# A change to a kernel

A Trainium2 kernel in Tile. Each change is traced through the code before it is run; then its result is given, and at the end why.

## The inputs

From the reference program:

~~~python
D_MODEL = 2048
BATCH = 1
SEQ = 256
DEPTH = 2
PLE_DIM = 256
MIX_WIDTH = D_MODEL
NSA_HEADS = 16
NSA_KV_HEADS = 4
NSA_WIDTH = MIX_WIDTH // 2
NSA_HEAD_DIM = NSA_WIDTH // NSA_HEADS
NSA_KV_WIDTH = NSA_KV_HEADS * NSA_HEAD_DIM
CMP_LEN = 32
CMP_STRIDE = 16
SLC_BLOCK = 64
N_SELECT = 16
WINDOW = 512
Q_BLOCK = 128
LRU_WIDTH = MIX_WIDTH // 4
LRU_BLOCKS = 8
LRU_BLOCK_DIM = LRU_WIDTH // LRU_BLOCKS
CONV_WIDTH = 4
LRU_C = 8.0
GLA_WIDTH = MIX_WIDTH // 4
GLA_HEADS = 4
GLA_HEAD_DIM = GLA_WIDTH // GLA_HEADS
GLA_GATE_RANK = 16
GLA_GATE_TAU = 16.0
GLA_CHUNK = 64
D_FF = 4 * D_MODEL
EPS = 1e-6
NEG_INF = -1e30
IN_SIZES = (NSA_WIDTH, 6 * NSA_KV_WIDTH, 3 * NSA_HEADS,
            LRU_WIDTH, LRU_WIDTH,
            GLA_WIDTH, GLA_WIDTH, GLA_WIDTH, GLA_WIDTH, GLA_GATE_RANK)
D_IN = NSA_WIDTH + 6 * NSA_KV_WIDTH + 3 * NSA_HEADS + 2 * LRU_WIDTH + 4 * GLA_WIDTH + GLA_GATE_RANK
kernel_name = 'hybrid_nsa_rglru_gla_trunk'
~~~

The reference program's inputs, by name, type and shape:

~~~text
x: float32 [1, 256, 2048]
p: float32 [2, 1, 256, 256]
norm_mix_pre: float32 [2, 2048]
w_in: float32 [2, 2048, 5696]
nsa_cmp_w: float32 [2, 2, 2048, 64]
nsa_cmp_pe: float32 [2, 2, 32, 64]
lru_conv_w: float32 [2, 4, 512]
lru_conv_b: float32 [2, 512]
lru_wa: float32 [2, 8, 64, 64]
lru_ba: float32 [2, 512]
lru_wi: float32 [2, 8, 64, 64]
lru_bi: float32 [2, 512]
lru_lambda: float32 [2, 512]
gla_w_gate2: float32 [2, 16, 512]
gla_b_gate: float32 [2, 512]
gla_norm: float32 [2, 512]
w_out: float32 [2, 2048, 2048]
norm_mix_post: float32 [2, 2048]
norm_mlp_pre: float32 [2, 2048]
w_up: float32 [2, 2048, 8192]
w_down: float32 [2, 8192, 2048]
norm_mlp_post: float32 [2, 2048]
w_ple_gate: float32 [2, 2048, 2048]
w_ple: float32 [2, 256, 2048]
~~~

## The kernel

This version passes the check below.

~~~python
import math
from contextlib import ExitStack
import numpy as np
import concourse.bass as bass
import concourse.tile as tile
from concourse import mybir
from concourse._compat import with_exitstack
F32 = mybir.dt.float32
F32R = mybir.dt.float32r
U32 = mybir.dt.uint32
AF = mybir.ActivationFunctionType
ALU = mybir.AluOpType
AX = mybir.AxisListType
PSUM = bass.MemoryType.PSUM
P = 128
D = 2048
T = 256
DIN = 5696
DFF = 8192
NH = 16
PLE = 256
EPS = 1e-6
NEG = -1e30
Q0, KC0, VC0, KS0, VS0, KW0, VW0 = 0, 1024, 1280, 1536, 1792, 2048, 2304
G0, LX0, LY0, GQ0, GK0, GV0, GR0, Z0 = 2560, 2608, 3120, 3632, 4144, 4656, 5168, 5680
NBUF = 8
GRP = 4
NU = 24
NT2 = 9
NRAW = 4
RATE = 1.02
C_D, C_DC, C_SL, C_SLC, C_RV, C_GM, C_SM = 0, 256, 288, 352, 384, 386, 514
C_II = 770
C_ID = C_END = 834
def consts():
    c = np.zeros((P, C_END + P), np.float32)
    p = np.arange(P)
    slope = np.exp2(np.float32(-8.0) * np.arange(1, NH + 1, dtype=np.float32) / np.float32(NH)).astype(np.float32)
    c[:, C_ID:C_ID + P] = np.eye(P)
    c[:, C_II:C_II + 64] = np.concatenate([np.eye(64), np.eye(64)])
    c[:, C_D:C_D + 128] = p[None, :] - p[:, None] - 128
    c[:, C_D + 128:C_D + 256] = np.where(p[None, :] <= p[:, None], p[None, :] - p[:, None], NEG)
    for hf in range(2):
        t = p + 128 * hf
        d = t[:, None] - (16 * np.arange(15)[None, :] + 31)
        c[:, C_DC + 16 * hf:C_DC + 16 * hf + 15] = np.where(d >= 0, -d, NEG)
        c[:, C_DC + 16 * hf + 15] = 2 * NEG
        c[:, C_RV + hf] = (t >= 31)
    for cc in range(2):
        for f in range(4):
            for hf in range(2):
                for x in range(2):
                    sl = slope[8 * cc + 2 * f + x]
                    c[:, C_SL + (cc * 4 + f) * 8 + hf * 4 + x * 2:C_SL + (cc * 4 + f) * 8 + hf * 4 + x * 2 + 2] = sl
                    c[:, C_SLC + cc * 16 + hf * 8 + f * 2 + x] = sl
    c[:, C_GM:C_GM + P] = (p[:, None] <= p[None, :]) & (p[:, None] // 64 == p[None, :] // 64)
    c[:, C_SM:C_SM + 256] = (np.arange(256) % 64 != 0)[None, :]
    return c, slope
class Unit:
    def __init__(self, dmas, gz=None):
        self.dmas, self.gz = dmas, gz
class UT:
    def __init__(self, hi, lo):
        self.hi = [t.rearrange("p (k t) -> p k t", k=4) for t in hi]
        self.lo = [t.rearrange("p (k t) -> p k t", k=4) for t in lo]
    def get(self, kt, t0=0, t1=T):
        return self.hi[kt // 4][:, kt % 4, t0:t1], self.lo[kt // 4][:, kt % 4, t0:t1]
class UW:
    def __init__(self, units):
        self.raw = units
        self.u = [t.rearrange("p (k x t) -> p k x t", k=2, x=2) for t in units]
    def get(self, kt, t0=0, t1=T):
        u = self.u[kt // 2][:, kt % 2]
        return u[:, 0, t0:t1], u[:, 1, t0:t1]
    def both(self, kt):
        return self.raw[kt // 2][:, (kt % 2) * 512:(kt % 2) * 512 + 512]
class Trunk:
    def __init__(self, ctx, tc, a, depth, dbg=None):
        self.tc, self.nc, self.a, self.depth, self.dbg = tc, tc.nc, a, depth, dbg
        self.n = 0
        pool = lambda name, **k: ctx.enter_context(tc.tile_pool(name=name, bufs=1, **k))
        self.sb = pool("sb")
        self.ps = pool("ps", space=PSUM)
        self.cst()
        self.stream = []
        self.loaded = []
        self.bg = []
        self.nrm = [None, None]
        self.par = []
        self.credit = 0.0
    def nm(self, s):
        self.n += 1
        return f"{s}{self.n}"
    def st(self, shape, tag, bufs, dt=F32):
        return self.sb.tile(shape, dt, tag=tag, bufs=bufs, name=self.nm(tag))
    def unit(self, dt=F32):
        return self.st([P, 1024], "u", NU, dt)
    def t2(self, dt=F32):
        return self.st([P, 512], "t2", NT2, dt)
    def sm(self, w=8):
        return self.st([P, w], f"sm{w}", 16 if w <= 8 else 8)
    def acc(self):
        return self.ps.tile([P, 512], F32, tag="acc", bufs=4, name=self.nm("acc"))
    def sc(self):
        return self.ps.tile([P, 512], F32, tag="sc", bufs=2, name=self.nm("sc"))
    def tr(self):
        return self.ps.tile([P, 512], F32, tag="tr", bufs=2, name=self.nm("tr"))
    def dma(self, dst, src):
        self.nc.sync.dma_start(dst, src)
    def split(self, hi, lo, src):
        self.nc.scalar.copy(hi, src)
        self.nc.vector.tensor_sub(lo, src, hi.bitcast(F32))
    def tt(self, out, a, b, op=ALU.mult):
        self.nc.vector.tensor_tensor(out, a, b, op=op)
    def stt(self, out, a, s, b, op0=ALU.mult, op1=ALU.add):
        self.nc.vector.scalar_tensor_tensor(out, a, s, b, op0=op0, op1=op1)
    def ts(self, out, a, s1, s2=None, op0=ALU.mult, op1=ALU.add):
        if s2 is None:
            self.nc.vector.tensor_scalar(out, a, s1, None, op0=op0)
        else:
            self.nc.vector.tensor_scalar(out, a, s1, s2, op0=op0, op1=op1)
    def actf(self, out, a, f, **k):
        self.nc.scalar.activation(out, a, f, **k)
    def mm(self, out, l, r, start, stop):
        self.nc.tensor.matmul(out, l, r, start=start, stop=stop, skip_group_check=True)
    def cst(self):
        nc = self.nc
        self.c = self.sb.tile([P, C_END], F32, name="cst")
        self.id_ = self.sb.tile([P, P], F32, name="ident")
        self.dma(self.id_, self.a["cst"][:, C_ID:C_ID + P])
        self.ident = self.id_
        for _ in range(2):
            self.mm(self.sc(), self.id_, self.id_[:, None, :].to_broadcast([P, 4, P]), True, True)
        self.mhalf = self.sb.tile([P, 8], F32, name="mhalf")
        nc.gpsimd.memset(self.mhalf, -0.5)
    def cst2(self):
        nc, c = self.nc, self.c
        self.dma(c, self.a["cst"][:, 0:C_END])
        self.vc = self.sb.tile([P, 4, 2, 64], F32, name="vcmp")
        nc.gpsimd.memset(self.vc, 0.0)
    def ensure(self, i):
        nc = self.nc
        while len(self.loaded) <= min(i, len(self.stream) - 1):
            u = self.stream[len(self.loaded)]
            raw = self.st([P, 1024], "raw", NRAW)
            hi = self.st([P, 1024], "hi", NBUF, F32R)
            lo = self.st([P, 1024], "lo", NBUF, F32R)
            for dst, src in u.dmas:
                self.dma(dst(raw), src)
            if u.gz is None:
                self.split(hi, lo, raw)
            else:
                hv, lv = (x[:, 0:640].rearrange("p (k n) -> p k n", k=2) for x in (hi, lo))
                if u.gz[1] == 0:
                    self.gz = self.unit()
                    gzr = self.gz.rearrange("p (k n) -> p k n", k=16)
                    for o, c, n in ((0, Z0, 16), (16, G0, 48)):
                        self.dma(gzr[:, :, o:o + n],
                                 self.a["w_in"][u.gz[0]][:, c:c + n].rearrange("(k p) n -> p k n", p=P))
                gz = self.gz[:, u.gz[1] * 128:u.gz[1] * 128 + 128].rearrange("p (k n) -> p k n", k=2)
                self.split(hv[:, :, 0:256], lv[:, :, 0:256], raw[:, 0:512].rearrange("p (k n) -> p k n", k=2))
                self.split(hv[:, :, 256:320], lv[:, :, 256:320], gz)
            self.loaded.append((hi, lo))
    def pump(self, us):
        self.credit = min(self.credit + us * RATE, 4.0)
        while self.credit > 0 and self.bg:
            g = self.bg[0]
            try:
                self.credit -= next(g)
                if len(self.bg) > 1 and g in self.par:
                    self.bg.append(self.bg.pop(0))
            except StopIteration:
                self.bg.pop(0)
        if not self.bg:
            self.credit = 0.0
    def drain(self, gen):
        while gen in self.bg:
            try:
                next(self.bg[0])
            except StopIteration:
                self.bg.pop(0)
    def form_a(self, base, nu, k0, ut, evac, grp=1, kpu=2, w=512, ring=None):
        accs = [(ring or self.acc)() for _ in range(2)]
        self.ensure(base)
        for g in range(0, nu, grp):
            us = range(g, min(nu, g + grp))
            for hf in range(2):
                for u in us:
                    self.ensure(base + u)
                    hi, lo = self.loaded[base + u]
                    for k in range(kpu):
                        kt = k0 + kpu * u + k
                        uh, ul = ut.get(kt, hf * 128, hf * 128 + 128)
                        wh, wl = hi[:, k * w:k * w + w], lo[:, k * w:k * w + w]
                        last = u == nu - 1 and k == kpu - 1
                        o = accs[hf][:, 0:w]
                        self.mm(o, uh, wh, u == 0 and k == 0, False)
                        self.mm(o, uh, wl, False, False)
                        self.mm(o, ul, wh, False, last)
                    if hf:
                        self.ensure(base + u + NBUF)
                    self.pump(0.72 * kpu * w / 1024)
                if g + grp >= nu:
                    evac(hf, accs[hf])
    def banks(self, which):
        if which == "acc":
            return [self.acc() for _ in range(4)]
        return [self.sc(), self.sc(), self.tr(), self.tr()]
    def form_b(self, base, nu, ut, evac, w=256, which=None, dst=None):
        nf, kpu = w // 128, 1024 // w
        accs = [self.acc() for _ in range(nf)] if which is None else self.banks(which)
        self.ensure(base)
        for u in range(nu):
            self.ensure(base + u)
            hi, lo = self.loaded[base + u]
            for x in range(2):
                for f in range(nf):
                    o = accs[f]
                    for k in range(kpu):
                        kt = kpu * u + k
                        sl = slice(k * w + f * 128, k * w + f * 128 + 128)
                        last = u == nu - 1 and k == kpu - 1
                        if x == 0:
                            self.mm(o, hi[:, sl], ut.both(kt), u == 0 and k == 0, False)
                        else:
                            self.mm(o[:, 0:T], lo[:, sl], ut.get(kt)[0], False, last)
            self.ensure(base + u + NBUF)
            self.pump(1.4)
        for b in range(nf // 2):
            t = self.t2() if dst is None else dst
            for f in range(2):
                o, s = accs[2 * b + f], t[:, f * 256:f * 256 + 256]
                self.nc.scalar.copy(s, o[:, T:2 * T])
                self.tt(s, o[:, 0:T], s, ALU.add)
            if evac:
                evac(b, t)
    def var(self, ss, out, eps=EPS):
        s = self.sm()
        self.nc.vector.reduce_sum(s[:, 0:1], ss, axis=AX.X)
        self.ts(out, s[:, 0:1], 1.0 / D, eps)
    def rstd(self, ss, eps=EPS, keep=None):
        s = self.sm() if keep is None else keep
        self.var(ss, s[:, 0:1], eps)
        self.nc.gpsimd.tensor_tensor(s[:, 1:2], s[:, 0:1], self.mhalf[:, 0:1], op=ALU.pow)
        return s[:, 1:2]
    def sumsq(self, src, dst):
        j = self.t2()
        self.actf(j, src, AF.Square, accum_out=dst)
    def to_t(self, src, n, hf, ut):
        b = self.tr()
        for k in range(4):
            self.nc.tensor.transpose(b[:, k * 128:k * 128 + 128], src[:, k * 128:k * 128 + 128], self.ident)
        bv = b.rearrange("p (k t) -> p k t", k=4)
        sl = slice(hf * 128, hf * 128 + 128)
        for x in range(2):
            u = ut.u[2 * n + x]
            self.split(u[:, :, 0, sl], u[:, :, 1, sl], bv[:, 2 * x:2 * x + 2])
    def new_ut(self, n=8):
        return UW([self.unit(F32R) for _ in range(n)])
    def gain(self, name, i):
        g = [self.unit(), self.unit()]
        for k in range(2):
            self.dma(g[k], self.a[name][i, k * 1024:k * 1024 + 1024].partition_broadcast(P))
        return g
    @staticmethod
    def col(units, n):
        return units[n // 2][:, (n % 2) * 512:(n % 2) * 512 + 512]
    def pre_norm(self, hf, hg, ss, ut):
        self.nrm[hf] = self.st([P, 4], "nrm", 4)
        r = self.rstd(ss, keep=self.nrm[hf])
        for n in range(4):
            c = self.col(hg, n)
            self.ts(c, c, r)
            self.to_t(c, n, hf, ut)
    def plan(self):
        a = self.a
        s = self.stream
        self.base = {}
        def add(key, units):
            self.base[key] = len(s)
            s.extend(units)
        def std(w, r0, c0, n=8):
            return [Unit([(lambda x: x.rearrange("p (k n) -> p k n", k=2),
                           w[r0 + u * 256:r0 + u * 256 + 256, c0:c0 + 512].rearrange("(k p) n -> p k n", p=P))])
                    for u in range(n)]
        def narrow(w, c0):
            return [Unit([(lambda x: x.rearrange("p (k n) -> p k n", k=4),
                           w[u * 512:u * 512 + 512, c0:c0 + 256].rearrange("(k p) n -> p k n", p=P))])
                    for u in range(4)]
        for i in range(self.depth):
            w = a["w_in"][i]
            def cols(u, kpu, tot, o, c, n):
                return (lambda x: x[:, 0:kpu * tot].rearrange("p (k n) -> p k n", k=kpu)[:, :, o:o + n],
                        w[u * kpu * P:(u + 1) * kpu * P, c:c + n].rearrange("(k p) n -> p k n", p=P))
            add((i, "vw"), [Unit([cols(u, 4, 256, 0, VW0, 256)]) for u in range(4)])
            add((i, "vs"), [Unit([cols(u, 2, 256, 0, VS0, 256)], (i, u)) for u in range(8)])
            for b, c in enumerate((KC0, VC0)):
                add((i, "c", b), narrow(w, c))
            for b, c in enumerate((KS0, KW0)):
                add((i, "k", b), narrow(w, c))
            for c in range(4):
                add((i, "q", c), narrow(w, 256 * c))
            for key, c in (("gv", GV0), ("gr", GR0)):
                add((i, key), std(w, 0, c))
            for key, c in (("gk", GK0), ("gq", GQ0), ("lx", LX0), ("ly", LY0)):
                for b in range(2):
                    add((i, key, b), narrow(w, c + 256 * b))
            w = a["w_out"][i]
            for n in range(4):
                add((i, "o1", n), std(w, 0, n * 512, 4))
            for n in range(4):
                add((i, "o2", n), std(w, 1024, n * 512, 4))
            for n in range(2):
                add((i, "pl", n), std(a["w_ple"][i], 0, n * 512, 1))
            for r in range(4):
                for c in range(4):
                    add((i, "up", r, c), std(a["w_up"][i], 0, (r * 4 + c) * 512))
                for n in range(4):
                    add((i, "dn", r, n), std(a["w_down"][i], r * 2048, n * 512))
            for n in range(2, 4):
                add((i, "pl", n), std(a["w_ple"][i], 0, n * 512, 1))
            for n in range(4):
                add((i, "pg", n), std(a["w_ple_gate"][i], 0, n * 512))
    def load_params(self, i):
        a = self.a
        rows = self.st([P, P], "rows", 1)
        self.dma(rows[0:16], a["lru_conv_w"][i].rearrange("k (c p) -> (k c) p", p=P))
        for k, nme in enumerate(("lru_conv_b", "lru_ba", "lru_bi", "lru_lambda", "gla_b_gate")):
            self.dma(rows[16 + 4 * k:20 + 4 * k], a[nme][i].rearrange("(c p) -> c p", p=P))
        pe = a["nsa_cmp_pe"][i].rearrange("v (lp l) d -> (v lp) l d", l=2)
        self.dma(rows[36:68].rearrange("p (l d) -> p l d", l=2), pe)
        for l in range(2):
            self.dma(rows[68:100, 64 - l * 64:128 - l * 64], pe[:, l])
        return rows
    def params(self, rows):
        b = self.tr()
        self.nc.tensor.transpose(b[:, 0:100], rows[0:100], self.ident[0:100, 0:100])
        pc = self.st([P, 100], "pc", 2)
        self.nc.vector.tensor_copy(pc, b[:, 0:100])
        self.pc = pc
        self.cw = lambda k, c: pc[:, 4 * k + c:4 * k + c + 1]
        self.pe = lambda kv, sw: pc[:, 36 + 16 * kv + 32 * sw:52 + 16 * kv + 32 * sw]
        lam = pc[:, 28:32]
        w = self.st([P, 40], "lam", 2)
        ab, e, num, d, w2, acc, sp4 = (w[:, 4 * k:4 * k + 4] for k in range(7))
        hb = w[:, 28:36]
        self.actf(ab, lam, AF.Abs)
        self.actf(e, ab, AF.Exp, scale=-1.0)
        self.ts(d, e, 2.0, op0=ALU.add)
        self.nc.vector.reciprocal(d, d)
        self.tt(num, e, d)
        self.tt(w2, num, num)
        self.ts(acc, w2, 1.0 / 17)
        for m in (15, 13, 11, 9, 7, 5, 3):
            self.stt(acc, acc, 1.0 / m, w2, op0=ALU.add, op1=ALU.mult)
        self.stt(acc, acc, 1.0, num, op0=ALU.add, op1=ALU.mult)
        self.ts(ab, lam, -1.0, 0.0, op0=ALU.mult, op1=ALU.max)
        self.stt(sp4, acc, 2.0, ab, op0=ALU.mult, op1=ALU.add)
        self.ts(sp4, sp4, 4.0)
        self.ts(num, sp4, -1.0)
        self.ts(hb, pc[:, 20:28], 0.5)
        self.sp4, self.nsp4, self.hba, self.hbi = sp4, num, hb[:, 0:4], hb[:, 4:8]
    def layer(self, i, ut):
        nc, a = self.nc, self.a
        B = lambda *k: self.base[(i,) + k]
        wk = [self.unit(), self.unit()]
        for kv in range(2):
            self.dma(wk[kv].rearrange("p (l n) -> p l n", l=16),
                     a["nsa_cmp_w"][i, kv].rearrange("(l p) n -> p l n", p=P))
        v = self.unit().rearrange("p (h b n) -> p h b n", h=2, b=2)
        self.form_a(B("vw"), 4, 0, ut, lambda hf, acc: nc.scalar.copy(v[:, hf, 1], acc[:, 0:256]), 2, 4, 256)
        gt = self.st([P, 2, 48], "gt", 1)
        z = self.sm(32)
        def ev_vs(hf, acc):
            nc.scalar.copy(v[:, hf, 0], acc[:, 0:256])
            nc.vector.tensor_copy(z[:, hf * 16:hf * 16 + 16], acc[:, 256:272])
            self.actf(gt[:, hf], acc[:, 272:320], AF.Tanh, scale=0.5)
        rows = self.load_params(i)
        self.form_a(B("vs"), 8, 0, ut, ev_vs, 1, 2, 320)
        self.ts(gt, gt, 0.5, 0.5)
        gtv = self.st([P, 2, 16], "gtv", 1)
        self.tt(gtv, gt.rearrange("p h (n b) -> p h n b", b=3)[:, :, :, 0],
                self.c[:, C_RV:C_RV + 2, None].to_broadcast([P, 2, 16]))
        self.gt, self.gtv = gt, gtv
        gzt = self.st([16, T], "gzt", 1)
        b = self.tr()
        for hf in range(2):
            nc.tensor.transpose(b[0:16, hf * 128:hf * 128 + 128], z[:, hf * 16:hf * 16 + 16], self.ident)
        nc.scalar.copy(gzt, b[0:16, 0:T])
        kcu = self.unit()
        kc = kcu.rearrange("p (s c t) -> p s c t", s=2, c=2)
        for x in range(2):
            self.form_b(B("c", x), 4, ut, None, dst=kcu[:, x * 512:x * 512 + 512])
        self.params(rows)
        cm = {}
        self.bg.append(self.compress(kc, wk, cm))
        kh, kl = [], []
        for _ in range(2):
            t = self.unit(F32R)
            kh.append(t.rearrange("p (g b t) -> p g b t", g=2, b=2))
            t = self.unit(F32R)
            nc.gpsimd.memset(t.bitcast(F32)[64:128], 0.0)
            kl.append(t.rearrange("p (g b t) -> p g b t", g=2, b=2))
        def ev_k(b, acc):
            for c in range(2):
                for gp in range(2):
                    sl, so = slice(gp * 64, gp * 64 + 64), slice(64 - gp * 64, 128 - gp * 64)
                    pv = acc[sl, c * 256:c * 256 + 256]
                    nc.scalar.copy(kh[c][sl, gp, b], pv)
                    nc.vector.tensor_sub(kl[c][0:64, gp, b], pv, kh[c][sl, gp, b].bitcast(F32))
                    nc.scalar.copy(kh[c][so, gp, b], pv)
        for x in range(2):
            self.form_b(B("k", x), 4, ut, lambda b, t: ev_k(x, t))
        if self.dbg:
            for c in range(2):
                self.dbg("kh", [kh[c].rearrange("p g b t -> p (g b t)"), kl[c].rearrange("p g b t -> p (g b t)")])
        nhi = [self.unit(F32R) for _ in range(2)]
        nlo = [self.unit(F32R) for _ in range(2)]
        nsa = []
        for c in range(2):
            qa = [self.unit(F32R).rearrange("p (j t) -> p j t", j=4) for _ in range(2)]
            def ev_q(b, acc):
                for f in range(2):
                    for x in range(2):
                        j = 2 * f + x
                        s = float(np.float32(0.125) / self.slope[8 * c + 4 * b + j])
                        sl = slice(x * 64, x * 64 + 64)
                        pv = acc[sl, f * 256:f * 256 + 256]
                        nc.scalar.activation(qa[b][sl, j], pv, AF.Copy, scale=s)
                        if x:
                            nc.scalar.activation(qa[b][0:64, j], pv, AF.Copy, scale=s)
                        self.stt(qa[b][64:128, j], pv, s, qa[b][sl, j].bitcast(F32), op0=ALU.mult, op1=ALU.subtract)
            for x in range(2):
                self.form_b(B("q", 2 * c + x), 4, ut, lambda b, t: ev_q(x, t))
            if self.dbg:
                self.dbg("qa", [x.rearrange("p j t -> p (j t)") for x in qa])
            g = self.nsa(c, qa, kh, kl, v, cm, nhi[c], nlo[c])
            nsa.append(g)
            self.bg.append(g)
        gv = self.unit().rearrange("p (h n) -> p h n", h=2)
        self.form_a(B("gv"), 8, 0, ut, lambda hf, acc: nc.scalar.copy(gv[:, hf], acc))
        gg = self.unit().rearrange("p (h n) -> p h n", h=2)
        def ev_r(hf, acc):
            t = self.t2()
            self.actf(t, acc, AF.Tanh, scale=0.5)
            self.stt(gg[:, hf], t, 1.0, acc, op0=ALU.add, op1=ALU.mult)
        self.form_a(B("gr"), 8, 0, ut, ev_r)
        kt_, qt_ = self.unit(), self.unit()
        def proj(key, dst):
            for x in range(2):
                self.form_b(B(key, x), 4, ut, None, dst=dst[:, x * 512:x * 512 + 512])
        proj("gk", kt_)
        proj("gq", qt_)
        gl = []
        g_gla = self.gla(i, gzt, kt_, qt_, gv, gg, gl)
        self.bg.append(g_gla)
        xt = self.unit()
        proj("lx", xt)
        yt = self.unit()
        ll = []
        g_lru = self.lru(i, xt, yt, ll)
        self.bg.append(g_lru)
        self.par += [g_gla, g_lru]
        proj("ly", yt)
        for g in nsa:
            self.drain(g)
        mix = UT(nhi, nlo)
        pt = [self.t2(F32R).rearrange("p (k t) -> p k t", k=2) for _ in range(2)]
        for hf in range(2):
            praw = self.t2()[:, 0:256]
            self.dma(praw, a["p"][i, 0, hf * 128:hf * 128 + 128])
            b = self.tr()
            for k in range(2):
                nc.tensor.transpose(b[:, k * 128:k * 128 + 128], praw[:, k * 128:k * 128 + 128], self.ident)
            sl = slice(hf * 128, hf * 128 + 128)
            self.split(pt[0][:, :, sl], pt[1][:, :, sl], b[:, 0:256].rearrange("p (k t) -> p k t", k=2))
        class PT:
            def get(s, kt, t0, t1):
                return pt[0][:, kt, t0:t1], pt[1][:, kt, t0:t1]
        gpost = self.gain("norm_mix_post", i)
        y = [[self.unit(), self.unit()] for _ in range(2)]
        for n in range(4):
            self.form_a(B("o1", n), 4, 0, mix, lambda hf, acc: nc.scalar.copy(self.col(y[hf], n), acc))
        self.drain(g_gla)
        self.drain(g_lru)
        (ghi, glo), (lhi, llo) = gl, ll
        mix = UT(nhi + [lhi, ghi], nlo + [llo, glo])
        if self.dbg:
            self.dbg("mixhi", [nhi[0], nhi[1], lhi, ghi])
            self.dbg("mixlo", [nlo[0], nlo[1], llo, glo])
        gpre = self.gain("norm_mlp_pre", i)
        ss = [self.sm(4) for _ in range(2)]
        u2 = self.new_ut()
        def post(hf, n, acc, gpost, y, ss):
            yc = self.col(y[hf], n)
            self.tt(yc, acc, yc, ALU.add)
            self.sumsq(yc, ss[hf][:, n:n + 1])
            self.tt(yc, yc, self.col(gpost, n))
        epsc = [self.st([P, 1], "epsc", 2) for _ in range(2)]
        def ev_o2(hf, acc):
            with self.tc.high_priority():
                post(hf, n, acc, gpost, y, ss)
                if n == 3:
                    r = self.rstd(ss[hf])
                    nr = self.nrm[hf]
                    for m in range(4):
                        h = self.h[hf][m]
                        self.stt(h, self.col(y[hf], m), r, h)
                        t = self.t2()
                        self.stt(t, h, nr[:, 1:2], self.col(gpre, m), op0=ALU.mult, op1=ALU.mult)
                        self.to_t(t, m, hf, u2)
        def finish_norm():
            for hf in range(2):
                s2, v = self.sm(4), self.sm()
                for m in range(4):
                    self.sumsq(self.h[hf][m], s2[:, m:m + 1])
                self.var(s2, v[:, 0:1])
                nc.vector.reciprocal(v[:, 1:2], self.nrm[hf][:, 0:1])
                self.tt(v[:, 2:3], v[:, 0:1], v[:, 1:2])
                self.stt(epsc[hf], v[:, 2:3], EPS, v[:, 2:3], op0=ALU.mult, op1=ALU.mult)
        for n in range(4):
            self.form_a(B("o2", n), 4, 8, mix, ev_o2, GRP if n == 3 else 1)
        if self.dbg:
            self.dbg("h1", [self.h[hf][n] for hf in range(2) for n in range(4)])
        pp = [[self.unit(), self.unit()] for _ in range(2)]
        def ple(n):
            def ev(hf, acc):
                with self.tc.high_priority():
                    nc.scalar.mul(self.col(pp[hf], n), acc, 0.5)
            self.form_a(B("pl", n), 1, 0, PT(), ev)
        ple(0)
        ple(1)
        y = [[self.unit(), self.unit()] for _ in range(2)]
        ss = [self.sm(4) for _ in range(2)]
        for r in range(4):
            hid = self.new_ut()
            for c in range(4):
                def ev_up(b, t):
                    self.stt(t, t, 0.0, t, op0=ALU.max, op1=ALU.mult)
                    u = hid.u[2 * c + b]
                    self.split(u[:, :, 0], u[:, :, 1], t.rearrange("p (k t) -> p k t", k=2))
                if r == 0 and c == 0:
                    def ev_up0(hf, acc):
                        rl, sq = self.t2(), self.t2()
                        self.actf(rl, acc, AF.Relu)
                        self.tt(sq, rl, rl)
                        self.to_t(sq, 0, hf, hid)
                    self.form_a(B("up", r, c), 8, 0, u2, ev_up0, GRP)
                else:
                    self.form_b(B("up", r, c), 8, u2, ev_up, 512, "sc" if (r > 0) == (c % 2 == 0) else "acc")
            if r == 0:
                finish_norm()
            if r == 3:
                gpost = self.gain("norm_mlp_post", i)
                u3 = self.new_ut()
            for n in range(4):
                def ev_dn(hf, acc):
                    yc = self.col(y[hf], n)
                    if r == 0:
                        nc.scalar.copy(yc, acc)
                    elif r < 3:
                        self.tt(yc, acc, yc, ALU.add)
                    else:
                        with self.tc.high_priority():
                            post(hf, n, acc, gpost, y, ss)
                            if n == 3:
                                rs = self.rstd(ss[hf], epsc[hf])
                                for m in range(4):
                                    h = self.h[hf][m]
                                    self.stt(h, self.col(y[hf], m), rs, h)
                                    self.to_t(h, m, hf, u3)
                self.form_a(B("dn", r, n), 8, 0, hid, ev_dn, GRP if r == 3 and n == 3 else 1,
                            ring=(self.sc, self.tr)[n] if r > 0 and n < 2 else self.acc)
        ple(2)
        ple(3)
        if self.dbg:
            self.dbg("h2", [self.h[hf][n] for hf in range(2) for n in range(4)])
        last = i == self.depth - 1
        ss = [self.sm(4) for _ in range(2)]
        if not last:
            gpre = self.gain("norm_mix_pre", i + 1)
            hg = [[self.unit(), self.unit()] for _ in range(2)]
            u4 = self.new_ut()
        def ev_pg(hf, acc):
            t = self.t2()
            h = self.h[hf][n]
            pc = self.col(pp[hf], n)
            with self.tc.high_priority():
                w = 256 if last and n == 3 and hf else 512
                for c in range(0, 512, w):
                    sl = slice(c, c + w)
                    self.actf(t[:, sl], acc[:, sl], AF.Tanh, scale=0.5)
                    self.stt(t[:, sl], t[:, sl], 1.0, pc[:, sl], op0=ALU.add, op1=ALU.mult)
                    self.tt(h[:, sl], h[:, sl], t[:, sl], ALU.add)
                    if last:
                        self.dma(self.a["out"][0, hf * 128:hf * 128 + 128, n * 512 + c:n * 512 + c + w], h[:, sl])
                if not last:
                    self.sumsq(h, ss[hf][:, n:n + 1])
                    self.tt(self.col(hg[hf], n), h, self.col(gpre, n))
                    if n == 3:
                        self.pre_norm(hf, hg[hf], ss[hf], u4)
        for n in range(4):
            self.form_a(B("pg", n), 8, 0, u3, ev_pg, GRP if n in (0, 3) else 1)
        return None if last else u4
    def compress(self, kc, wk, cm):
        nc = self.nc
        blkk = self.unit()
        nc.gpsimd.memset(blkk, 0.0)
        bk = blkk.rearrange("p (l g c n) -> p l g c n", l=16, g=2, c=2)
        bv = []
        for y in range(2):
            t = self.unit()
            nc.gpsimd.memset(t, 0.0)
            bv.append(t.rearrange("p (l c g n) -> p l c g n", l=8, c=2, g=2))
        for l in range(2):
            for gp in range(2):
                sl, sg = slice(l * 64, l * 64 + 64), slice(gp * 64, gp * 64 + 64)
                for kv in range(2):
                    pe = self.pe(kv, l ^ gp)[sg].rearrange("p (y x) -> p y x", y=2)
                    src = kc[sg, kv].rearrange("p c (m x l) -> p l x c m", x=8, l=2)[:, l]
                    for y in range(2):
                        pb = pe[:, y, :, None, None].to_broadcast([64, 8, 2, 15])
                        if kv == 0:
                            self.tt(bk[sl, y * 8:y * 8 + 8, gp, :, 0:15], src[:, :, :, y:y + 15], pb, ALU.add)
                        else:
                            self.tt(bv[y][sl, :, :, gp, 0:15], src[:, :, :, y:y + 15], pb, ALU.add)
                yield 1.3
        wkv = [w.rearrange("p (l n) -> p l n", l=16) for w in wk]
        b = self.tr()
        for lp in range(16):
            for gp in range(2):
                self.mm(b[gp * 64:gp * 64 + 64, 0:32], wkv[0][:, lp], bk[:, lp, gp].rearrange("p c n -> p (c n)"),
                        lp == 0, lp == 15)
            if lp % 4 == 3:
                yield 0.8
        kc2 = self.st([P, 2, 2, 2, 16], "kc2", 1, F32R)
        nc.gpsimd.memset(kc2.bitcast(F32), 0.0)
        for gp in range(2):
            sl, so = slice(gp * 64, gp * 64 + 64), slice(64 - gp * 64, 128 - gp * 64)
            pv = b[sl, 0:32].rearrange("p (c n) -> p c n", c=2)
            nc.scalar.copy(kc2[sl, :, gp, 0], pv)
            nc.vector.tensor_sub(kc2[0:64, :, gp, 1], pv, kc2[sl, :, gp, 0].bitcast(F32))
            nc.scalar.copy(kc2[so, :, gp, 0], pv)
        b = self.tr()
        for lp in range(16):
            x = lp % 2
            self.mm(b[x * 64:x * 64 + 64, 0:128], wkv[1][:, lp], bv[lp // 8][:, lp % 8].rearrange("p c g n -> p (c g n)"),
                    lp < 2, lp >= 14)
            if lp % 4 == 3:
                yield 0.8
        vt = self.t2()[:, 0:128]
        nc.scalar.copy(vt, b[:, 0:128])
        b = self.tr()
        self.mm(b[:, 0:64], vt, self.c[:, C_II:C_II + 64], True, True)
        for g in range(4):
            for x in range(2):
                nc.scalar.copy(self.vc[x * 32:x * 32 + 32, g, x], b[g * 32:g * 32 + 32, 0:64])
        cm["k"] = kc2
        yield 0.8
    def seed(self, S, d, n):
        self.nc.scalar.copy(S.rearrange("p (x k) -> p x k", x=n), d[:, None, :].to_broadcast([P, n, 512 // n]))
    def nsa(self, c, qa, kh, kl, v, cm, mhi, mlo):
        nc = self.nc
        qs = lambda j, hf: qa[j // 4][:, j % 4, hf * 128:hf * 128 + 128]
        S = self.sc()
        Sv = S.rearrange("p (h j x n) -> p h j x n", h=2, j=8, x=2)
        for hf in range(2):
            for j in range(8):
                o = S[:, (hf * 8 + j) * 32:(hf * 8 + j) * 32 + 32]
                self.mm(o, qs(j, hf), cm["k"][:, c, j // 4].rearrange("p x n -> p (x n)"), hf == 0 and j == 0, True)
        dc = self.c[:, C_DC:C_DC + 32].rearrange("p (h n) -> p h n", h=2)
        t = self.t2()[:, 0:256].rearrange("p (h j n) -> p h j n", h=2, j=8)
        for hf in range(2):
            self.tt(t[:, hf], Sv[:, hf, :, 0], dc[:, hf, None, :].to_broadcast([P, 8, 16]), ALU.add)
        t = t.rearrange("p h j n -> p (h j) n")
        Sx = S.rearrange("p (g x n) -> p g x n", g=16, x=2)
        self.tt(t, t, Sx[:, :, 1], ALU.add)
        Sg = t
        mx = self.sm(16)
        nc.vector.tensor_reduce(mx, Sg, axis=AX.X, op=ALU.max, negate=True)
        pc = self.t2().rearrange("p (x n) -> p x n", n=32)
        nc.gpsimd.memset(pc, 0.0)
        self.tt(t, Sg, mx[:, :, None].to_broadcast([P, 16, 16]), ALU.add)
        self.tt(t, t, self.c[:, C_SLC + c * 16:C_SLC + c * 16 + 16, None].to_broadcast([P, 16, 16]))
        pcv = pc[:, :, 0:16]
        self.actf(pcv, t, AF.Exp)
        yield 1.2
        den = self.sm(16)
        nc.vector.reduce_sum(den, pcv, axis=AX.X)
        nc.vector.reciprocal(den, den)
        self.tt(den.rearrange("p (h j) -> p h j", h=2), den.rearrange("p (h j) -> p h j", h=2),
                self.gtv[:, :, 8 * c:8 * c + 8])
        self.tt(pcv, pcv, den[:, :, None].to_broadcast([P, 16, 16]))
        pct = self.unit()
        nc.gpsimd.memset(pct[64:128], 0.0)
        pctv = pct.rearrange("p (j t) -> p j t", j=4)
        for jj in range(2):
            b = self.tr()
            for x in range(2):
                for hf in range(2):
                    j = 2 * jj + x
                    nc.tensor.transpose(b[0:64, (2 * x + hf) * 128:(2 * x + hf) * 128 + 128],
                                        pc[:, hf * 8 + 2 * j:hf * 8 + 2 * j + 2].rearrange("p g n -> p (g n)"), self.ident)
            nc.scalar.copy(pct[0:64, jj * 512:jj * 512 + 512], b[0:64, :])
        yield 1.5
        for j in range(4):
            mx, nb, den = self.sm(), self.sm(), self.sm()
            sl8 = self.c[:, C_SL + (c * 4 + j) * 8:C_SL + (c * 4 + j) * 8 + 8]
            pts = []
            gp = j // 2
            for st in range(3):
                S = self.sc()
                if st == 0:
                    self.seed(S, self.c[:, C_D + 128:C_D + 256], 4)
                    for x in range(2):
                        o = S[:, x * 256:x * 256 + 256]
                        self.mm(o, qs(2 * j + x, 0), kh[c][:, gp, :, 0:128], False, False)
                        self.mm(o, qs(2 * j + x, 0), kl[c][:, gp, :, 0:128], False, True)
                    m0, mw = 0, 4
                else:
                    self.seed(S, self.c[:, C_D:C_D + 256], 2)
                    x = st - 1
                    self.mm(S, qs(2 * j + x, 1), kh[c][:, gp].rearrange("p b k -> p (b k)"), False, False)
                    self.mm(S, qs(2 * j + x, 1), kl[c][:, gp].rearrange("p b k -> p (b k)"), False, True)
                    m0, mw = 4 + 2 * x, 2
                nc.vector.tensor_reduce(mx[:, m0:m0 + mw], S.rearrange("p (x k) -> p x k", x=mw), axis=AX.X, op=ALU.max,
                                        negate=True)
                self.tt(nb[:, m0:m0 + mw], mx[:, m0:m0 + mw], sl8[:, m0:m0 + mw])
                pe = self.t2()
                kk = 512 // mw
                for x in range(mw):
                    h = 8 * c + 2 * j + (x // 2 if st == 0 else st - 1)
                    self.actf(pe[:, x * kk:x * kk + kk], S[:, x * kk:x * kk + kk], AF.Exp,
                              bias=nb[:, m0 + x:m0 + x + 1], scale=float(self.slope[h]),
                              accum_out=den[:, m0 + x:m0 + x + 1])
                pts.append((pe, m0, mw, kk))
                yield 1.1
            cf = self.sm()
            nc.vector.reciprocal(cf, den)
            gv = self.gt.rearrange("p h (c j g b) -> p h c j g b", c=2, g=2, j=4)[:, :, c, j, :, 1:3]
            self.tt(cf.rearrange("p (h g b) -> p h g b", h=2, g=2), cf.rearrange("p (h g b) -> p h g b", h=2, g=2), gv)
            for pe, m0, mw, kk in pts:
                for x in range(mw):
                    self.ts(pe[:, x * kk:x * kk + kk], pe[:, x * kk:x * kk + kk], cf[:, m0 + x:m0 + x + 1])
            yield 1.4
            PT = [self.unit()[:, 0:768].rearrange("p (b k) -> p b k", b=2) for _ in range(2)]
            for st, (pe, m0, mw, kk) in enumerate(pts):
                b = self.tr()
                for x in range(4):
                    nc.tensor.transpose(b[:, x * 128:x * 128 + 128], pe[:, x * 128:x * 128 + 128], self.ident)
                if st == 0:
                    for x in range(2):
                        nc.scalar.copy(PT[x][:, :, 0:128], b[:, x * 256:x * 256 + 256].rearrange("p (b k) -> p b k", b=2))
                elif st == 1:
                    nc.scalar.copy(PT[0][:, :, 128:384], b.rearrange("p (b k) -> p b k", b=2))
                else:
                    nc.vector.tensor_copy(PT[1][:, :, 128:384], b.rearrange("p (b k) -> p b k", b=2))
            yield 1.2
            o = self.tr()[:, 0:T]
            g = 2 * c + gp
            for x in range(2):
                self.mm(o[x * 64:x * 64 + 64], self.vc[:, g, x], pctv[:, j], True, False)
            for br in range(2):
                for kb in range(2):
                    for x in range(2):
                        self.mm(o[x * 64:x * 64 + 64, kb * 128:T], v[:, kb, br, g * 64:g * 64 + 64],
                                PT[x][:, br, (256 if kb else 0):(384 if kb else 256)], False, br == 1 and kb == 1)
            self.split(mhi[:, j * 256:j * 256 + 256], mlo[:, j * 256:j * 256 + 256], o)
            yield 0.5
    def gla_gate(self, gzt, wg2, e1, e2):
        nc = self.nc
        ab, mn = self.unit(), self.unit()
        for b in range(2):
            px = self.sc()
            for x in range(2):
                h = 2 * b + x
                pv = px[:, x * 256:x * 256 + 256]
                self.mm(pv, wg2[:, h * 128:h * 128 + 128], gzt[0:16, :], x == 0, True)
            for x in range(2):
                h = 2 * b + x
                pv = px[:, x * 256:x * 256 + 256]
                bc = self.pc[:, 32 + h:33 + h]
                self.actf(ab[:, h * 256:h * 256 + 256], pv, AF.Abs, bias=bc)
                self.ts(mn[:, h * 256:h * 256 + 256], pv, bc, 0.0, op0=ALU.add, op1=ALU.min)
            yield 1.0
        self.actf(ab, ab, AF.Exp, scale=-1.0)
        self.actf(ab, ab, AF.Ln, bias=1.0)
        self.tt(mn, mn, ab, ALU.subtract)
        yield 2.5
        for h in range(4):
            sl = slice(h * 256, h * 256 + 256)
            nc.vector.tensor_tensor_scan(ab[:, sl], self.c[:, C_SM:C_SM + 256], mn[:, sl], 0.0, op0=ALU.mult, op1=ALU.add)
        self.actf(e1, ab, AF.Exp, scale=1.0 / 16)
        self.actf(e2, ab, AF.Exp, scale=-1.0 / 16)
        yield 1.4
    def gla(self, i, gzt, kt, qt, gv, gg, gl):
        nc = self.nc
        small = self.unit()
        wg2, ng = small[0:16, 0:512], small[:, 512:1024]
        self.dma(wg2, self.a["gla_w_gate2"][i])
        self.dma(ng, self.a["gla_norm"][i].partition_broadcast(P))
        e1, e2 = self.unit(), self.unit()
        yield from self.gla_gate(gzt, wg2, e1, e2)
        self.tt(kt, kt, e2)
        yield 1.1
        self.stt(qt, qt, 128.0 ** -0.5, e1, op0=ALU.mult, op1=ALU.mult)
        yield 1.1
        for hf in range(2):
            self.tt(gg[:, hf], gg[:, hf], ng)
        yield 1.1
        ev = e1.rearrange("p (h n t) -> p h n t", h=4, n=4)
        ke = self.unit()
        self.tt(ke.rearrange("p (x t) -> p x t", t=64), kt.rearrange("p (x t) -> p x t", t=64),
                e1.rearrange("p (x t) -> p x t", t=64)[:, :, 63:64].to_broadcast([P, 16, 64]))
        yield 2.5
        ket = self.unit().rearrange("p (h n) -> p h n", h=2)
        for hf in range(2):
            b = self.tr()
            for h in range(4):
                nc.tensor.transpose(b[:, h * 128:h * 128 + 128], ke[:, h * 256 + hf * 128:h * 256 + hf * 128 + 128], self.ident)
            nc.scalar.copy(ket[:, hf], b)
        yield 1.0
        Ss = [None]
        for n in range(3):
            b = self.sc()
            sl = slice((n % 2) * 64, (n % 2) * 64 + 64)
            for h in range(4):
                hs = slice(h * 128, h * 128 + 128)
                self.mm(b[:, hs], ket[sl, n // 2, hs], gv[sl, n // 2, hs], h == 0, True)
            s = self.t2()
            if n == 0:
                nc.scalar.copy(s, b)
            else:
                for h in range(4):
                    hs = slice(h * 128, h * 128 + 128)
                    self.stt(s[:, hs], Ss[-1][:, hs], ev[:, h, n, 63:64], b[:, hs])
            Ss.append(s)
            yield 0.8
        ss = self.sm(8)
        ghi, glo = self.unit(F32R), self.unit(F32R)
        gl += [ghi, glo]
        ov = []
        for hf in range(2):
            b = self.sc()
            am = self.t2()
            nc.gpsimd.memset(am, 0.0)
            for h in range(4):
                sl = slice(h * 256 + hf * 128, h * 256 + hf * 128 + 128)
                self.mm(b[:, h * 128:h * 128 + 128], kt[:, sl], qt[:, sl], h == 0, True)
            nc.vector.copy_predicated(am.rearrange("p (h t) -> p h t", h=4),
                                      self.c[:, C_GM:C_GM + P].bitcast(U32)[:, None, :].to_broadcast([P, 4, P]),
                                      b.rearrange("p (h t) -> p h t", h=4))
            o = self.tr()
            for h in range(4):
                hs = slice(h * 128, h * 128 + 128)
                self.mm(o[:, hs], am[:, hs], gv[:, hf, hs], h == 0, False)
                for x in range(2):
                    n = 2 * hf + x
                    if n:
                        self.mm(o[x * 64:x * 64 + 64, hs], qt[:, h * 256 + n * 64:h * 256 + n * 64 + 64], Ss[n][:, hs],
                                False, True)
            yield 1.0
            os_ = self.t2()
            nc.scalar.copy(os_, o)
            j = self.t2()
            self.actf(j, os_, AF.Square)
            nc.vector.reduce_sum(ss[:, hf * 4:hf * 4 + 4], j.rearrange("p (h n) -> p h n", h=4), axis=AX.X)
            ov.append(os_)
            yield 1.0
        self.ts(ss, ss, 1.0 / 128, EPS)
        nc.gpsimd.tensor_tensor(ss, ss, self.mhalf, op=ALU.pow)
        self.ts(ss, ss, 0.5)
        yield 2.5
        for hf in range(2):
            o = ov[hf].rearrange("p (h n) -> p h n", h=4)
            self.tt(o, o, ss[:, hf * 4:hf * 4 + 4, None].to_broadcast([P, 4, P]))
            self.tt(ov[hf], ov[hf], gg[:, hf])
            yield 1.5
            b = self.tr()
            for h in range(4):
                nc.tensor.transpose(b[:, h * 128:h * 128 + 128], ov[hf][:, h * 128:h * 128 + 128], self.ident)
            sl = slice(hf * 128, hf * 128 + 128)
            self.split(ghi.rearrange("p (h t) -> p h t", h=4)[:, :, sl], glo.rearrange("p (h t) -> p h t", h=4)[:, :, sl],
                       b.rearrange("p (h t) -> p h t", h=4))
            yield 1.8
    def lru(self, i, xt, yt, ll):
        nc = self.nc
        wb = self.unit()
        nc.gpsimd.memset(wb, 0.0)
        wbd = []
        for g, nme in enumerate(("lru_wa", "lru_wi")):
            t = wb[:, g * 512:g * 512 + 512].rearrange("p (c n) -> p c n", c=4)
            for x in range(2):
                self.dma(t[x * 64:x * 64 + 64, :, x * 64:x * 64 + 64],
                         self.a[nme][i].rearrange("(c x) p n -> x p c n", x=2)[x])
            wbd.append(t)
        xc = self.unit()
        c4 = lambda t, c: t[:, c * 256:c * 256 + 256]
        for c in range(4):
            o = c4(xc, c)
            x = c4(xt, c)
            self.ts(o, x, self.cw(3, c), self.pc[:, 16 + c:17 + c])
            for k in range(3):
                self.stt(o[:, 3 - k:T], x[:, 0:T - 3 + k], self.cw(k, c), o[:, 3 - k:T])
            yield 1.3
        ti, aa, tz = (self.unit() for _ in range(3))
        tr_ = self.unit()
        for g, (dst, hb) in enumerate(((tr_, self.hba), (ti, self.hbi))):
            for b in range(2):
                px = self.sc()
                for x in range(2):
                    c = 2 * b + x
                    self.mm(px[:, x * 256:x * 256 + 256], wbd[g][:, c], c4(xc, c), x == 0, True)
                for x in range(2):
                    c = 2 * b + x
                    self.actf(c4(dst, c), px[:, x * 256:x * 256 + 256], AF.Tanh, bias=hb[:, c:c + 1], scale=0.5)
                yield 0.8
        for c in range(4):
            s, ns = self.sp4[:, c:c + 1], self.nsp4[:, c:c + 1]
            self.actf(c4(aa, c), c4(tr_, c), AF.Exp, bias=ns, scale=ns)
            self.actf(c4(tz, c), c4(tr_, c), AF.Tanh, bias=s, scale=s)
            yield 0.8
        self.tt(tr_, aa, aa)
        yield 1.1
        self.stt(tz, tr_, 1.0, tz, op0=ALU.add, op1=ALU.mult)
        yield 1.1
        self.actf(tz, tz, AF.Sqrt, scale=0.25)
        self.stt(ti, ti, 1.0, xc, op0=ALU.add, op1=ALU.mult)
        yield 1.1
        self.tt(ti, ti, tz)
        yield 1.1
        for c in range(4):
            nc.vector.tensor_tensor_scan(c4(xc, c), c4(aa, c), c4(ti, c), 0.0, op0=ALU.mult, op1=ALU.add)
            if c % 2:
                yield 0.7
        self.actf(tz, yt, AF.Square)
        self.ts(tz, tz, 0.044715, 1.0)
        self.tt(tz, tz, yt)
        yield 1.5
        self.actf(tz, tz, AF.Tanh, scale=math.sqrt(2.0 / math.pi))
        self.stt(tz, tz, 1.0, yt, op0=ALU.add, op1=ALU.mult)
        yield 1.1
        self.stt(xc, xc, 0.5, tz, op0=ALU.mult, op1=ALU.mult)
        yield 1.1
        lhi, llo = self.unit(F32R), self.unit(F32R)
        ll += [lhi, llo]
        self.split(lhi, llo, xc)
        yield 1.1
    def run(self):
        self.plan()
        a = self.a
        self.h = [[self.sb.tile([P, 512], F32, name=f"h{hf}{n}") for n in range(4)] for hf in range(2)]
        ut = self.new_ut()
        for hf in range(2):
            for n in range(4):
                self.dma(self.h[hf][n], a["x"][0, hf * 128:hf * 128 + 128, n * 512:n * 512 + 512])
            if hf == 0:
                gpre = self.gain("norm_mix_pre", 0)
                self.ensure(1)
            ss = self.sm(4)
            with self.tc.high_priority():
                for n in range(4):
                    self.sumsq(self.h[hf][n], ss[:, n:n + 1])
                self.nrm[hf] = self.st([P, 4], "nrm", 4)
                r = self.rstd(ss, keep=self.nrm[hf])
                for n in range(4):
                    t = self.t2()
                    self.actf(t, self.h[hf][n], AF.Copy, scale=r)
                    self.tt(t, t, self.col(gpre, n))
                    self.to_t(t, n, hf, ut)
        self.cst2()
        for i in range(self.depth):
            ut = self.layer(i, ut)
@with_exitstack
def trunk(ctx, tc, args, depth=2, dbg=None):
    k = Trunk.__new__(Trunk)
    k.slope = consts()[1]
    k.__init__(ctx, tc, args, depth, dbg)
    k.run()
_INS = ['x', 'p', 'norm_mix_pre', 'w_in', 'nsa_cmp_w', 'nsa_cmp_pe', 'lru_conv_w', 'lru_conv_b', 'lru_wa', 'lru_ba',
        'lru_wi', 'lru_bi', 'lru_lambda', 'gla_w_gate2', 'gla_b_gate', 'gla_norm', 'w_out', 'norm_mix_post',
        'norm_mlp_pre', 'w_up', 'w_down', 'norm_mlp_post', 'w_ple_gate', 'w_ple']
def kernel(**inputs):
    import concourse.bacc as _bacc
    from concourse.bass_utils import run_bass_kernel_spmd as _run
    nc = _bacc.Bacc("TRN2", target_bir_lowering=False, num_devices=1, dynamic_dma_scratch_size=1024)
    arrays, args = {}, {}
    for name in _INS:
        arrays[f"in_{name}_dram"] = np.ascontiguousarray(inputs[name])
    arrays["in_cst_dram"] = consts()[0]
    for name in _INS + ["cst"]:
        a = arrays[f"in_{name}_dram"]
        args[name] = nc.dram_tensor(f"in_{name}_dram", a.shape, mybir.dt.from_np(a.dtype), kind="ExternalInput").ap()
    args["out"] = nc.dram_tensor("out_0_dram", (1, T, D), F32, kind="ExternalOutput").ap()
    with tile.TileContext(nc) as tc:
        trunk(tc, args)
    r = _run(nc, [arrays], core_ids=[0])
    return r.results[0]["out_0_dram"]
~~~

## The check

Each version is built for the chip and then run in the instruction-level simulator with its race detector on. The run must end, and the outputs must be finite and agree with the reference within bounds. A version can fail by a data race, a semaphore race, a deadlock, NaN or inf, wrong values, a read of memory that it has not written, or a refusal by the build. The simulator fills memory that was never written with NaN and refuses most reads of bytes that still belong to an earlier tile. Tile gives a tile its slot at its first write; tiles of one tag take their slots in the order in which the code first writes them, while other ready work may be reordered; a deadlock over slots is found when the kernel is built. The race detector takes semaphore waits and drains, with what follows from them, as order. Queue order serves between TensorE's matmuls and transposes, except in the row-tile case below; on another engine it does not order a compute instruction's write after an earlier compute instruction's read, whatever the distance. It also counts as data races, when nothing orders them, two engines on one PSUM bank and 32-partition quadrant, reads included; two matmuls from different row tiles of one tiling mode into one bank and quadrant; and two Pool instructions in which different Q7 cores both read or both write the same 16 partitions, the cores being counted from each operand's start partition. A wait on an engine's compute instruction covers its earlier compute instructions. Most reads of SBUF or PSUM bytes last written under another tensor's name are refused, padding included.

## Change 1, to the kernel above

~~~diff
--- before.py
+++ after.py
@@ -368,7 +368,7 @@
             self.dma(wk[kv].rearrange("p (l n) -> p l n", l=16),
                      a["nsa_cmp_w"][i, kv].rearrange("(l p) n -> p l n", p=P))
         v = self.unit().rearrange("p (h b n) -> p h b n", h=2, b=2)
-        self.form_a(B("vw"), 4, 0, ut, lambda hf, acc: nc.scalar.copy(v[:, hf, 1], acc[:, 0:256]), 2, 4, 256)
+        self.form_a(B("vw"), 4, 0, ut, lambda hf, acc: nc.scalar.copy(v[:, hf, 1], acc[:, 0:256]), 4, 4, 256)
         gt = self.st([P, 2, 48], "gt", 1)
         z = self.sm(32)
         def ev_vs(hf, acc):
@@ -399,7 +399,6 @@
             t = self.unit(F32R)
             kh.append(t.rearrange("p (g b t) -> p g b t", g=2, b=2))
             t = self.unit(F32R)
-            nc.gpsimd.memset(t.bitcast(F32)[64:128], 0.0)
             kl.append(t.rearrange("p (g b t) -> p g b t", g=2, b=2))
         def ev_k(b, acc):
             for c in range(2):
@@ -409,6 +408,7 @@
                     nc.scalar.copy(kh[c][sl, gp, b], pv)
                     nc.vector.tensor_sub(kl[c][0:64, gp, b], pv, kh[c][sl, gp, b].bitcast(F32))
                     nc.scalar.copy(kh[c][so, gp, b], pv)
+                nc.scalar.copy(kl[c][64:128, :, b], kl[c][0:64, :, b].bitcast(F32))
         for x in range(2):
             self.form_b(B("k", x), 4, ut, lambda b, t: ev_k(x, t))
         if self.dbg:
@@ -527,7 +527,7 @@
             def ev(hf, acc):
                 with self.tc.high_priority():
                     nc.scalar.mul(self.col(pp[hf], n), acc, 0.5)
-            self.form_a(B("pl", n), 1, 0, PT(), ev)
+            self.form_a(B("pl", n), 1, 0, PT(), ev, ring=self.acc if n % 2 else self.sc)
         ple(0)
         ple(1)
         y = [[self.unit(), self.unit()] for _ in range(2)]
@@ -605,12 +605,12 @@
     def compress(self, kc, wk, cm):
         nc = self.nc
         blkk = self.unit()
-        nc.gpsimd.memset(blkk, 0.0)
         bk = blkk.rearrange("p (l g c n) -> p l g c n", l=16, g=2, c=2)
+        nc.gpsimd.memset(blkk.rearrange("p (x n) -> p x n", n=16)[:, :, 15:16], 0.0)
         bv = []
         for y in range(2):
             t = self.unit()
-            nc.gpsimd.memset(t, 0.0)
+            nc.gpsimd.memset(t.rearrange("p (x n) -> p x n", n=32)[:, :, 15:32], 0.0)
             bv.append(t.rearrange("p (l c g n) -> p l c g n", l=8, c=2, g=2))
         for l in range(2):
             for gp in range(2):
~~~

### Trace

1. The diff, in order.
 - `form_a(B("vw"), ...)`: `grp` 2 → 4 with `nu`=4, `kpu`=4, `w`=256; touches the "hi"/"lo" rings, two "acc" banks, and the emission order of `v` and `gz` in tag "u".
 - `kl`: the Pool memset of rows 64:128 goes; `ev_k` gains an ACT copy of rows 0:64 into rows 64:128, per `c`.
 - `ple`: the ring becomes `self.sc` for n = 0, 2 and `self.acc` for n = 1, 3.
 - `compress`: full memsets of `blkk` and the two `bv` tiles shrink to column 15 of every 16, and columns 15:32 of every 32.

2. Grouping. `range(0, 4, 4)` gives one group: hf 0 with u = 0..3, evac(0), hf 1 with u = 0..3, evac(1). `start` is true only at u=0, k=0 and `last` only at u=3, k=3, each half in its own bank, so each accumulation is complete. Could the weight ring stall? hf 0 needs base+0..3, four of 8 slots. At hf 1, u=0 the matmuls precede `self.ensure(base + u + NBUF)`, so unit 8 takes unit 0's slot after its last reader is emitted. At u=3, unit 11 replaces unit 3 in the same way. No later instruction has to release a slot.

3. Side effect in layer 0: loading unit 4 allocates `gz`. `run` loads only units 0 and 1, and hf 0 loads 2 and 3; so `gz` is now first written at hf 1, after evac(0) writes `v`. The order in tag "u" swaps. Live there: `ut` 8, `gpre` 2, `wk` 2, `v`, `gz` = 14 of 24. In layer 1, prefetch from `pg` at n=3, u=7 reaches index +15, units 0..7 of the layer, so `gz` was written earlier, as before. The swap costs nothing.

4. `kl` values. `qa` holds q-high in rows 0:64 and q-low in 64:128; `kh` holds k-high in both halves. The `kl` product was qh·kl + ql·0; it becomes qh·kl + ql·kl. Is that wrong? The exact product includes ql·kl, so the added term is tiny and goes towards exactness.

5. `kl` coverage. `form_b` with nf=2 calls evac once, and the lambda passes x as `b`: 0, then 1. For each c, gp = 0 and 1 write `kl[c][0:64, gp, b]`; the new line sits in the `c` loop after both, copying [64, 2, 256]. After x=1, all g, b, t are written in both halves. The readers `kl[c][:, gp, :, 0:128]` and `kl[c][:, gp]` come in `nsa`, queued after both passes. The ACT copy reads what DVE wrote to the same tile, a RAW dependency that Tile tracks.

6. Operand legality: ACT, SBUF to SBUF, 64 partitions starting at 0 and at 64, F32 view in, F32R out. The surrounding `nc.scalar.copy(kh[c][so, gp, b], pv)` makes the same kind of half-to-half move. The output is written as F32R for the matmul. First writes of `kl` move later, which shortens lifetimes in "u".

7. `ple` ring. `accs` takes two "sc" tiles, and "sc" has two slots. Does anything still hold one? Before `ple(0)`, `drain` has run over both `nsa` generators, `g_gla` and `g_lru`; `self.bg` is then empty, so `pump` emits nothing between. For `ple(2)`, earlier "sc" tiles belong to `dn` n=0 and `up`, all evacuated in code already emitted. Afterwards `banks` at r=0, c=1 asks for two "sc" slots, released once `ev` has read both. The ACT `mul` depends on its group's matmuls; banks stay whole per tile.

8. `blkk`: 16·2·2·16 = 1024, so 64 runs of 16. The memset writes n=15. The adds write `bk[sl, y*8:y*8+8, gp, :, 0:15]`: l gives both row halves, y gives l-index 0..7 and 8..15, gp gives g, both c are whole. Every (row, l, g, c) gets 0:15. Complete, no NaN.

9. `bv[y]`: 8·2·2·32 = 1024, 32 runs of 32. The memset writes 15:32; `bv[y][sl, :, :, gp, 0:15]` writes the rest for both row halves, both gp, both y. The 128-column matmul operand is fully written, and `yield`s come before the readers.

10. Pool and DVE now write disjoint bytes, so no mutual order is needed. Could DVE write before the slot is freed? Each writer belongs to the tile whose slot release Tile orders; `pct`, with Pool on rows 64:128 and ACT on 0:64, already has this form. All memsets in `compress` start at partition 0, so Q7 cores keep their own partitions in them.

11. Weighing. No fault was found. The riskiest new access is the matmul read of `bv` and `blkk` after partial memsets, closed by the `0:15` adds over every l, gp, y. Next is the `kl` copy, closed by its place after the gp loop. The forecast is a pass.

Verdict before the run: it passes the check (chance of passing: 91 in 100).

### Result

The version passed the check. It also gave the right result on a Trainium2 chip.

## Why change 1 passed

A near version read memory that it had not written, or went out of bounds:

~~~text
RuntimeError: Attempt to read data for sbuf tensor u159_837 (id: 154) accessed memory that's partially uninitialized
~~~

From that version to this one:

~~~diff
--- before.py
+++ after.py
@@ -611,5 +611,5 @@
         for y in range(2):
             t = self.unit()
-            nc.gpsimd.memset(t[:, 0:512].rearrange("p (x n) -> p x n", n=16)[:, :, 15:16], 0.0)
+            nc.gpsimd.memset(t.rearrange("p (x n) -> p x n", n=32)[:, :, 15:32], 0.0)
             bv.append(t.rearrange("p (l c g n) -> p l c g n", l=8, c=2, g=2))
         for l in range(2):
~~~

The easiest place to break was `compress`, where the full memsets of `blkk` and the two `bv` tiles went, so every column the DVE adds skip must be cleared by the shortened memset. In `bv` the view is "p (l c g n) -> p l c g n" with l=8, c=2, g=2, so n is 32 wide; the adds write `bv[y][sl, :, :, gp, 0:15]`. That leaves 15:32 of each of 32 runs, exactly what `t.rearrange("p (x n) -> p x n", n=32)[:, :, 15:32]` clears. In `blkk` n is 16, the adds write 0:15, and `[:, :, 15:16]` clears the rest. The loops over l, gp and y reach both row halves and every block.

The near version cleared `t[:, 0:512]` at column 15 of every 16. Seen in runs of 32, that covers columns 15 and 31 of the first 512 columns only. Columns 16:31 there, and 15:32 in the second half, stayed unwritten. The value matmul reads all 128 columns of `bv[lp // 8][:, lp % 8]`, so it met them; the message says "partially uninitialized". That `u159_837` is a `bv` tile is likely: the message does not name the reader, but only this line differs.

The rule on unwritten reads comes from the check.

The trace in hindsight. Step 9 decided it: 32 runs of 32, the adds on 0:15 and the memset on 15:32, with step 8 the same for `blkk`. Step 4 calls the new ql·kl term a move towards exactness; that holds, since rows 64:128 of `qa` hold the low part and `kl` now repeats its low part there. Recounts agree: 14 units live in step 3, index +15 at `pg` n=3, u=7. Step 10 rests its slot order on Tile's release and on the `pct` form; the pass settles that doubt in the simulator, and the chip run gave the right result.

To carry over. When a full memset is cut to the padding columns, derive the run length from the tile's own view and check that memset plus writes cover every column the matmul reads, tile by tile.
